# A change to a kernel

A Trainium2 kernel in raw Bass. Each change is traced through the code before it is run; then its result is given, and at the end why.

## The inputs

From the reference program:

~~~python
D_MODEL = 1024
BATCH = 1
SEQ = 512
DEPTH = 1
D_MIX = D_MODEL
EPS = 1e-6
ROPE_THETA = 10000.0
MLA_HEADS = 8
MLA_QK_NOPE = 64
MLA_QK_ROPE = 32
MLA_QK_DIM = MLA_QK_NOPE + MLA_QK_ROPE
MLA_V_DIM = 64
MLA_Q_RANK = 256
MLA_KV_RANK = 128
MLA_WIDTH = MLA_HEADS * MLA_V_DIM
ATTN_BLOCK = 128
RET_HEADS = 8
RET_HEAD_DIM = 64
RET_WIDTH = RET_HEADS * RET_HEAD_DIM
RET_CHUNK = 128
IN_SPLITS = (
    MLA_Q_RANK,
    MLA_KV_RANK,
    MLA_QK_ROPE,
    RET_WIDTH, RET_WIDTH, RET_WIDTH, RET_WIDTH,
)
IN_COLS = sum(IN_SPLITS)
PEER_HEADS = 8
PEER_N_KEYS = 128
PEER_N_EXPERTS = PEER_N_KEYS * PEER_N_KEYS
PEER_KEY_DIM = 256
PEER_HALF = PEER_KEY_DIM // 2
PEER_TOPK = 16
PEER_TOKEN_BLOCK = 128
DEPTH_2 = 2
N_MIXERS = 4
NORM_EPS = 1e-6
HEAD_DIM = 64
NEG_INF = -1e30
POOL_WINDOWS = (2, 4, 8, 16)
POOL_GROUP = D_MODEL // len(POOL_WINDOWS)
DIFF_HEADS = D_MODEL // (2 * HEAD_DIM)
DIFF_SUBLN_EPS = 1e-5
Q_BLOCK = 128
LRU_WIDTH = D_MODEL
LRU_BLOCKS = D_MODEL // HEAD_DIM
def setup_inputs(seed=0):
    out = dict(first_inputs(seed))
    for name, value in second_inputs(seed + 1).items():
        if name != "x":
            out[name + "_2"] = value
    return out
def setup_inputs(seed=0):
    import zlib
    import numpy as np
    out = dict(_drawn_inputs(seed))
    spreads = {}
    factors = {'g_q_norm': 8.0,
     'g_kv_norm': 3.652,
     'g_ret_norm': 11.146,
     'diff_lam_q1_2': 3.364,
     'ffn_conv_b_2': 4.471,
     'g_norm2': 4.142,
     'diff_lam_k2_2': 2.808}
    for name, (base, spread) in spreads.items():
        noise = np.random.default_rng([zlib.crc32(name.encode()), seed]).standard_normal(out[name].shape)
        drawn = base * np.exp(spread * noise) if base else spread * noise
        out[name] = jnp.asarray(drawn.astype(out[name].dtype))
    for name, factor in factors.items():
        out[name] = (out[name] * factor).astype(out[name].dtype)
    return out
~~~

## The kernel

This version passes the check below. Parts that the changes do not touch are left out, as marked.

~~~python
from contextlib import ExitStack
import numpy as np
import concourse.bass as bass
from concourse import mybir
F32 = mybir.dt.float32
F32R = mybir.dt.float32r
I32 = mybir.dt.int32
U32 = mybir.dt.uint32
ACT = mybir.ActivationFunctionType
ALU = mybir.AluOpType
AX = mybir.AxisListType.X
P = 128
D, T = 1024, 512
KT, TT = D // P, T // P
EPS = 1e-6
ROPE_THETA = 10000.0
MLA_H, NOPE, ROPE, MLA_V, Q_RANK = 8, 64, 32, 64, 256
MLA_QK = NOPE + ROPE
RET_H, RET_D = 8, 64
PEER_H, PEER_KEYS, TOPK = 8, 128, 16
N_EXP = PEER_KEYS * PEER_KEYS
DIFF_H, HD = 8, 64
# ... lines 23 to 30 left out
CHUNK, STAGES, SLOTS = 2048, 2, 4
C_LAT, C_KV, C_RQK, C_RG, C_RV = 0, 1, 2, 6, 8
C_UQ, C_UKV, C_OUT, C_QUERY, C_PEER = 10, 11, 12, 16, 24
# ... lines 34 to 47 left out
ONES, IDENT, SWAP64, SWAP96, BLOCKMEAN, CAUSAL, IOTA = range(7)
NTAB = 7
TB = 32
SP = 128
# ... lines 52 to 67 left out
        self.eng, self.sem, self.n = eng, sem, 0
# ... lines 69 to 72 left out
def build(nc, A, O):
    out = O.get("out")
    with ExitStack() as ctx:
        def sb(name, shape, dt=F32, scope=ctx):
            return scope.enter_context(nc.sbuf_tensor("sb_" + name, shape, dt))
        def sem(name):
            return ctx.enter_context(nc.semaphore(name))
        def sems(stage, *names):
            return {n: sem(stage + "_" + n) for n in names}
# ... lines 82 to 84 left out
        stage = [sb(f"stage{i}", [P, CHUNK]) for i in range(STAGES)]
# ... lines 86 to 88 left out
        tab = sb("tab", [P, NTAB, P])
# ... lines 90 to 93 left out
        scr = sb("scr", [P, 9, T])
# ... lines 95 to 100 left out
        sc = small[:, 8:8 + KT]
        ps = ctx.enter_context(nc.psum_tensor("ps", [P, 8, T], F32))
        def col(name, i=0, n=1):
            o, m = VEC[name]
            assert i + n <= m
            return vec[:, o + i:o + i + n]
        with ExitStack() as s1:
            ada = [sb(f"ada{i}", [P, CHUNK], scope=s1) for i in range(4)]
            ada_sum1 = sb("ada_sum1", [P, CHUNK], scope=s1)
# ... lines 110 to 127 stand in the diff
        with ExitStack() as s4:
            fromsel = sb("fromsel", [P, 3, TD], scope=s4)
            ga = [sb(f"ga{i}", [P, 2, TD], scope=s4) for i in range(2)]
            rows = [sb(f"rows{i}", [P, D], scope=s4) for i in range(2)]
            tok = sb("tok", [P, D], scope=s4)
# ... lines 133 to 135 left out
            with ExitStack() as s5:
# ... lines 137 to 166 left out
        both = tab[:, IDENT, :] if SLOT_GROUPS == 1 else sinkv[:, 0:SP]
        PAD = 8
# ... lines 169 to 172 left out
        with ExitStack() as s9:
            dqk = sb("dqk", [P, 16, T], scope=s9)
            dv = sb("dv", [P, TT, D], scope=s9)
            rope_d = sb("rope_d", [P, 2, T], scope=s9)
            dsw = sb("dsw", [P, 2, T], scope=s9)
        with ExitStack() as s10:
# ... lines 179 to 185 left out
            lastH, lastL = (sb(n, [P, T], F32R, scope=s10) for n in ("lastH", "lastL"))
        wd = A["w_scratch"]
        gd = A["g_scratch"]
# ... lines 189 to 194 stand in the diff
        w_begun = sem("w_begun")
        s_ada = sems("ada", "silu", "exp", "summed", "cols", "mod")
        s_norm = sems("norm", "diag", "spread", "sq", "sum", "rec", "root", "xr", "t", "hi", "lo")
        NORMS = (("norm1", KT, 1), ("normq", 2, 1), ("normkv", 1, 1), ("norm2", KT, 1), ("final1", KT, 0),
                 ("mix0", KT, 0), ("ffn0", KT, 1), ("mix1", KT, 1), ("ffn1", KT, 1), ("final2", KT, 0))
        NORM_GAIN = {"normq": "g_q", "normkv": "g_kv", "final1": "g_final", "mix0": "mix0", "ffn0": "ffn0",
                     "mix1": "mix1", "ffn1": "ffn1", "final2": "final"}
        COLUMN = ('norm1', 'norm2', 'mix1', 'final2')
        RUNNING = ('norm2', 'ffn1', 'mix1', 'final2')
# ... lines 204 to 210 stand in the diff
            for t in range(TT):
                m = pe.matmul(ps[:, bank + t, 0:weights.shape[1]], sq[:, t * P:(t + 1) * P], weights, start=first,
                              stop=last)
            return m
        FOLDED = ("ffn0", "mix1", "ffn1")
# ... lines 216 to 222 stand in the diff
                if n == name:
                    return at
                if n == "mix0" and what in ("sq", "sum"):
                    continue
                if what in ("rec", "root"):
                    at += 1
                elif what == "xr":
                    at += 0 if n in NORM_GAIN else tiles
                elif what == "t":
                    at += tiles if n in NORM_GAIN and n not in FOLDED else 0
                else:
                    at += tiles * split if what in ("hi", "lo") else tiles
        s_tab = sems("ropetab", "arg", "sin")
        s_turn = sems("turn", "proj", "copied", "perm", "roped")
        s_rp = sems("rproj", "proj", "gate", "value")
        s_rt = sems("ret", "scores", "decayed", "y", "ycopied", "ld0", "ld1", "ld2", "ld3")
        s_rn = sems("retn", "mean", "cent", "sq", "var", "rec", "root", "scaled", "spread", "gexp", "gated", "yn", "hi", "lo")
        s_mr = sems("mrope", "proj", "copied", "perm", "roped", "kr")
        s_mk = sems("mkv", "k", "kcopied", "v", "vcopied")
        s_ma = sems("mla", "scores", "negmax", "exp", "probs", "trans", "pt", "o", "hi", "lo")
        s_wo = sems("wout", "proj", "added")
        s_q = sems("query", "keys", "proj", "copied", "scores", "scopied", "top", "negbest", "gexp", "chosen",
                   "trans", "tcopied")
        s_w = sems("wbuild", "hits", "prod", "copied", "st0", "st1")
        s_u = sems("units", "a", "gelu", "st0", "st1")
        s_g = sems("rows", "tok", "copied", "at", "ld0", "ld1", "ld2", "ld3", "used", "gelu", "out")
        def row_landed(r, i=0, per=0):
            return 16 * (r // 4 + 1) + 4 * per * i
        s_e = sems("peer", "wg0", "wg1", "ga0", "ga1", "wa", "hi", "lo", "o", "added")
        s_p = sems("pool", "win", "proj", "added")
        s_f = sems("ffn", "proj", "conv", "gelu", "act", "hi", "lo", "o", "added")
# ... lines 254 to 260 left out
        def load(sp, c, src, c0=None):
# ... lines 262 to 297 left out
        def three(pe, dst, lh, ll, rh, rl, first, last, begins=False):
# ... lines 299 to 303 left out
        def product(pe, k, dst, cols, nkt, width, rH, rL, done, begins, arriving=None, inside=None):
# ... lines 305 to 328 left out
        def mla_bank(u):
            return (0, 1, 6, 7)[u % 4]
        def mla_row(u):
# ... lines 332 to 337 stand in the diff
            return t % 4
        def pair_columns(m):
            return sinkv[:, 22 - 2 * m:30 - 2 * m]
# ... lines 341 to 344 left out
        def _(sp):
            sp.dma_start(vec[:, :], A["vectors"]).then_inc(ld_const, 16)
            sp.dma_start(tab[:, :, :], A["tables"]).then_inc(ld_const, 16)
            sp.dma_start(xT[:, :, :], A["x_l"]).then_inc(ld_x, 16)
            for k in range(KT - 1):
                if k >= 4:
                    sp.wait_ge(s_ada["summed"], 2 * (k - 3))
                sp.dma_start(ada[k % 4][:, :], A["w_ada_l"][k]).then_inc(ld_ada[k % 4], 16)
            sp.wait_ge(s_ada["summed"], KT)
            for j in range(2):
                half = slice(j * D, (j + 1) * D)
                if j == 1:
                    sp.wait_ge(s_ada["summed"], KT + 2)
                sp.dma_start(ada[3][:, half], A["w_ada_l"][KT - 1][:, half]).then_inc(ld_ada[3 - 2 * j], 16)
# ... lines 359 to 362 left out
                         A["lams"].broadcast_to([P, 4 * HD])).then_inc(ld_const, 16)
            for k in range(8):
# ... lines 365 to 377 stand in the diff
            sp.dma_start(posi[:, :], A["positions_l"][:, T:2 * T].broadcast_to([P, T])).then_inc(ld_const, 16)
            load(sp, C_QUERY, A["w_query_l"][0])
# ... lines 380 to 454 left out
        def _(act):
            def norm(name, src, nkt, shifts=None, dstH=None, dstL=None, ready=None, mod_at=None,
                     late=None, pairs=False, squares=True, squared=None, beside=()):
                s = s_norm
                for k in range(nkt if squares else 0):
                    if ready:
                        act.wait_ge(ready[0], ready[1] + (k // 2 * 2 + 2 if pairs else k + 1))
                    if k >= 2 and name not in RUNNING:
                        act.wait_ge(s["sum"], n_at(name, "sum") + k - 1)
                    act.activation(square(k) if name in RUNNING else scr[:, k % 2, :], src(k),
                                   ACT.Square).then_inc(s["sq"], 1)
                    if name in FOLDED and not late:
                        act.activation(dstH[:, k, :], src(k), ACT.Identity,
                                       scale=col(NORM_GAIN[name], k)).then_inc(s["hi"], 1)
                if late:
                    act.wait_ge(*late)
                    for k in range(nkt):
                        act.activation(dstH[:, k, :], src(k), ACT.Identity,
                                       scale=col(NORM_GAIN[name], k)).then_inc(s["hi"], 1)
                if squared:
                    squared()
                if name == "mix1":
                    for c in beside:
                        split_hi_at(act, c)
                    beside = ()
                if name == "mix1":
                    return
                act.wait_ge(s["rec"], n_at(name, "rec") + 1)
                of, to = (colr[:, 1, :], colr[:, 2, :]) if name in COLUMN else (scr[:, 4, :], scr[:, 3, :])
                act.activation(to, of, ACT.Sqrt).then_inc(s["root"], 1)
                for c in beside:
                    split_hi_at(act, c)
                if mod_at:
                    act.wait_ge(s_ada["mod"], mod_at)
                if name in FOLDED:
                    return
                if name in NORM_GAIN:
                    for k in range(nkt if dstH is not None else 0):
                        act.wait_ge(s["t"], n_at(name, "t") + k + 1)
                        act.activation(dstH[:, k, :], norm_out(k), ACT.Copy).then_inc(s["hi"], 1)
                    return
                for k in range(nkt):
                    act.wait_ge(s["xr"], n_at(name, "xr") + k + 1)
                    act.activation(dstH[:, k, :], square(k), ACT.Identity, bias=shifts(k)).then_inc(s["hi"], 1)
            def rope_tables(n, tabs):
                for q in range(2):
                    act.wait_ge(s_tab["arg"], 2 * n + q + 1)
                    act.activation(tabs(q), tabs(q), ACT.Sin).then_inc(s_tab["sin"], 1)
            act.wait_ge(ld_const, 32)
            act.activation(sc1[:, :], col("c", 0, 8), ACT.Exp, scale=-1.0).then_inc(s_ada["exp"], 1)
            act.wait_ge(ld_x, 16)
            norm("norm1", lambda k: xT[:, k, :], KT, lambda k: mod[:, k:k + 1],
# ... lines 507 to 509 left out
            def load_decay(h):
                if h >= 4:
                    act.wait_ge(s_rt["decayed"], 2 * TT * (h // 2 - 1))
                act.dma_start(decay4[h % 4], A["decays"][h]).then_inc(s_rt[f"ld{h % 4}"], 16)
            act.wait_ge(s_norm["lo"], n_at("norm1", "lo") + KT)
            load_decay(0)
            load_decay(1)
            for t in range(4):
                n = P if t < 3 else MLA_QK
                act.wait_ge(s_turn["proj"], t + 1)
# ... lines 520 to 525 stand in the diff
                if t >= 2:
                    act.wait_ge(s_turn["roped"], 8 * late + t - 1)
                for q in range(4):
                    src, dst = slice(32 * (q ^ 1), 32 * (q ^ 1) + 32), slice(32 * q, 32 * q + 32)
                    op = act.activation(swapped(t, late)[dst, :], ps[src, bank, :], ACT.Copy)
                op.then_inc(s_turn["perm"], 1)
            for t in range(8):
                if t % 2 == 0:
                    split_hi_at(act, C_RQK + t // 2 + 2)
# ... lines 535 to 557 stand in the diff
                    load_decay(2 * m + 5)
# ... lines 559 to 564 stand in the diff
                act.wait_ge(s_rn["cent"], b + 1)
                act.activation(qk[:, 4 + 2 * b:6 + 2 * b, :], qk[:, 2 * b:2 * b + 2, :], ACT.Square
                               ).then_inc(s_rn["sq"], 1)
            act.wait_ge(s_rn["rec"], 1)
            act.activation(scr[0:RET_H, 3, :], scr[0:RET_H, 2, :], ACT.Sqrt).then_inc(s_rn["root"], 1)
# ... lines 570 to 579 stand in the diff
            split_hi_at(act, C_OUT)
            for h in range(MLA_H):
                act.wait_ge(s_mk["k"], h + 1)
                act.activation(kh[0:NOPE, h, :], ps[0:NOPE, h % 2, :], ACT.Copy).then_inc(s_mk["kcopied"], 1)
            split_hi_at(act, C_OUT + 1)
            def mla_pt(u):
                h, qt = u // TT, u % TT
                act.wait_ge(s_ma["trans"], u + 1)
                if u >= TT:
                    act.wait_ge(s_ma["o"], u - TT + 1)
                act.activation(scr[:, 2:2 + qt + 1, qt * P:(qt + 1) * P],
                               ps[:, 2 + u % 2, 0:(qt + 1) * P].rearrange("p (k n) -> p k n", n=P),
                               ACT.Copy).then_inc(s_ma["pt"], 1)
                if qt == 0 and h >= 1 and h % 2 == 0:
                    mla_hi(h // 2 - 1)
            def mla_hi(m):
                act.wait_ge(s_ma["o"], 2 * TT * (m + 1))
                act.activation(hH[:, m, :], ps[:, 4 + m % 2, :], ACT.Copy).then_inc(s_ma["hi"], 1)
            for u in range(MLA_H * TT):
# ... lines 599 to 604 left out
                act.activation(scr[:, mla_row(u), 0:n], ps[:, mla_bank(u), 0:n], ACT.Exp, bias=stats[:, 1, u:u + 1],
                               scale=MLA_QK ** -0.5, accum_out=stats[:, 2, u:u + 1]).then_inc(s_ma["exp"], 1)
# ... lines 607 to 610 left out
            def out_squares(name, c, at):
                split_hi_at(act, c + 2)
                split_hi_at(act, c + 3)
                for k in range(KT):
                    act.wait_ge(s_wo["added"], at + k + 1)
                    act.activation(square(k), xT[:, k, :], ACT.Square).then_inc(s_norm["sq"], 1)
# ... lines 617 to 817 left out
        def _(dve):
# ... lines 819 to 825 left out
            def refine(var, first, tmp, root):
                chain(dve.tensor_tensor(tmp, var, first, ALU.mult))
                chain(dve.scalar_tensor_tensor(tmp, tmp, -0.5, first, ALU.mult, ALU.mult))
                chain(dve.scalar_tensor_tensor(root, tmp, 1.5, first, ALU.add, ALU.mult))
# ... lines 830 to 852 left out
                dve.tensor_tensor(square(0), square(0), square(k), ALU.add).then_inc(s_norm["sum"], 1)
# ... lines 854 to 861 left out
            def norm(name, src, nkt, dst=None, dstL=None, dstH=None, gains=None, shifts=None):
                s = s_norm
                if name in FOLDED:
                    for k in range(nkt):
                        folded_low(name, src, k, dstL, dstH)
                    norm_root(name, nkt)
                    return
                norm_root(name, nkt)
                root = ps[:, column_banks(name)[1], :] if name in COLUMN else scr[:, 6, :]
                if name in COLUMN:
                    dve.wait_ge(s["spread"], {"norm1": 1, "norm2": 2, "final2": 6}[name])
                if name in NORM_GAIN:
                    for k in range(nkt):
                        if dst is None and k >= 4:
                            dve.wait_ge(s["lo"], n_at(name, "lo") + k - 3)
                        dve.scalar_tensor_tensor(norm_out(k) if dst is None else dst(k), src(k),
                                                 col(NORM_GAIN[name], k), root, ALU.mult,
                                                 ALU.mult).then_inc(s["t"], 1)
                    return
                scale_rows(name, src, range(nkt), gains, dstL, dstH, shifts)
            def scale_row(name, src, k, gains):
                root = ps[:, column_banks(name)[1], :]
# ... lines 884 to 898 left out
            def rope_args(n, tabs, positions, inv, temps=(5, 6), parts=(0, 1)):
                two_pi = 2.0 * np.pi
                hi = float(np.float32(6.28125))
                mid = float(np.float32(two_pi - hi))
                mid = float((np.float32(mid).view(np.uint32) & np.uint32(0xFFFFF000)).view(np.float32))
                lo = float(np.float32(two_pi - hi - mid))
# ... lines 905 to 918 left out
            def rope_sign(n, tabs, sign):
                dve.wait_ge(s_tab["sin"], 2 * n + 2)
                chain(dve.tensor_scalar(tabs(1), tabs(1), sign, None, ALU.mult))
# ... lines 922 to 943 left out
            for k in range(KT):
                if k % 2 == 0:
                    dve.wait_ge(ld_ada[k // 2], 16)
                ada_part(k, ada_sum1[:, D:2 * D], k + 1, k == 0)
            for k in range(1, KT):
                if k < KT - 1 and (k % 2 == 0 or k == 1):
                    dve.wait_ge(ld_ada[k // 2], 32)
                if k == KT - 1:
                    dve.wait_ge(ld_ada[1], 48)
# ... lines 953 to 955 left out
                if k == 3:
                    dve.wait_ge(s_ada["cols"], 1)
                    dve.tensor_tensor(mod[:, 8:16], ps[:, 1, 0:8], col("b_ada", 8, 8), ALU.add).then_inc(s_ada["mod"], 1)
                    dve.wait_ge(s_ada["mod"], 1)
                    gain(gain1, mod[:, 8:16], "g_norm1")
            norm1 = ("norm1", lambda k: xT[:, k, :])
            dve.wait_ge(s_ada["mod"], 2)
# ... lines 963 to 965 left out
            dve.wait_ge(s_ada["cols"], 2)
            chain(dve.tensor_tensor(mod[:, 0:8], ps[:, 2, 0:8], col("b_ada", 0, 8), ALU.add))
            split_lo_at(dve, 0)
            dve.wait_ge(s_ada["cols"], 3)
            dve.tensor_tensor(mod[:, 0:8], ps[:, 0, 0:8], mod[:, 0:8], ALU.add).then_inc(s_ada["mod"], 1)
            dve.wait_ge(s_ada["mod"], 3)
# ... lines 972 to 974 left out
            dve.wait_ge(ld_const, 64)
            dve.wait_ge(s_norm["lo"], n_at("norm1", "lo") + KT)
# ... lines 977 to 982 stand in the diff
                dve.wait_ge(s_turn["copied"], 4 + t + 1)
# ... lines 984 to 1018 stand in the diff
                if w >= 2:
                    dve.wait_ge(s_rt["y"], 2 * (w - 1))
                for half in range(2):
                    h = 2 * m + half
                    dve.wait_ge(s_rt["scores"], 2 * w + half + 1)
# ... lines 1024 to 1030 stand in the diff
                    dve.tensor_tensor(rg[:, 2 * b:2 * b + 2, :], rg[:, 2 * b:2 * b + 2, :], gate,
                                      ALU.mult).then_inc(s_rn["gated"], 1)
            dve.wait_ge(s_ada["cols"], 7)
            dve.tensor_tensor(mod[:, 16:48], ps[:, 3, 16:48], col("b_ada", 16, 32), ALU.add).then_inc(s_ada["mod"], 1)
            dve.wait_ge(s_ada["mod"], 4)
            gain(gain2, mod[:, 32:40], "g_norm2")
            for b in range(2):
                y = qk[:, 2 * b:2 * b + 2, :]
                dve.wait_ge(s_rn["mean"], 2 * b + 2)
                dve.tensor_tensor(y, y, ps[:, 6 * b:6 * b + 2, :], ALU.subtract).then_inc(s_rn["cent"], 1)
            chain(dve.tensor_copy(decay[0][0:RET_H, :].rearrange("p (h n) -> p h n", n=RET_D),
                                  tab[0:RET_H, IDENT, 0:RET_H].unsqueeze(2).broadcast_to([RET_H, RET_H, RET_D])))
            for m in range(4):
                dve.wait_ge(s_rn["sq"], m // 2 + 1)
                op = dve.scalar_tensor_tensor(qk[:, m, :], qk[:, m, :], col("g_ret", m), rg[:, m, :], ALU.mult, ALU.mult)
            chain(op)
            var, recip, root, scale = (scr[0:RET_H, q, :] for q in (1, 2, 3, 4))
            dve.wait_ge(s_rn["var"], 1)
            chain(dve.tensor_scalar(var, ps[0:RET_H, 2, :], EPS, None, ALU.add))
            dve.reciprocal(recip, var).then_inc(s_rn["rec"], 1)
            dve.wait_ge(s_rn["root"], 1)
            chain(dve.tensor_tensor(scale, var, root, ALU.mult))
            chain(dve.scalar_tensor_tensor(scale, scale, -0.5, root, ALU.mult, ALU.mult))
            dve.scalar_tensor_tensor(scale, scale, 1.5, root, ALU.add, ALU.mult).then_inc(s_rn["scaled"], 1)
            for m in range(4):
                dve.wait_ge(s_rn["spread"], m + 1)
                dve.tensor_tensor(qk[:, m, :], qk[:, m, :], ps[:, (0, 1, 6, 7)[m], :], ALU.mult).then_inc(s_rn["yn"], 1)
            mla_tabs = lambda q: scr[:, 7 + q, :]
            dve.wait_ge(s_mr["perm"], 1)
            rope(lat[0:MLA_QK, 3, :], ps[0:MLA_QK, 2, :], mla_tabs, MLA_QK, s_mr["kr"])
            dve.wait_ge(s_mr["kr"], 1)
            for h in range(MLA_H):
                dve.tensor_copy(kh[NOPE:MLA_QK, h, :], lat[NOPE:MLA_QK, 3, :]).then_inc(s_mr["kr"], 1)
            for h in range(MLA_H):
                dve.wait_ge(s_mr["perm"], h + 2)
                rope(qh[0:MLA_QK, h, :], ps[0:MLA_QK, 2 + (h + 1) % 2, :], mla_tabs, MLA_QK, s_mr["roped"])
                dve.wait_ge(s_mr["roped"], h + 1)
            split_lo_at(dve, C_OUT)
            for tt in range(TT):
                dve.wait_ge(s_mk["v"], tt + 1)
                dve.wait_ge(s_mr["kr"], MLA_H + 1)
                dve.tensor_copy(lat[:, tt, :], ps[:, 4 + tt % 2, :]).then_inc(s_mk["vcopied"], 1)
            split_lo_at(dve, C_OUT + 1)
            def mla_probs(u):
                n = (u % TT + 1) * P
                dve.wait_ge(s_ma["exp"], u + 1)
                chain(dve.reciprocal(stats[:, 3, u:u + 1], stats[:, 2, u:u + 1]))
# ... lines 1078 to 1081 left out
            def mla_low(m):
                dve.wait_ge(s_ma["hi"], m + 1)
                dve.tensor_tensor(hL[:, m, :], ps[:, 4 + m % 2, :], hH[:, m, :], ALU.subtract).then_inc(s_ma["lo"], 1)
# ... lines 1085 to 1343 left out
            for g, w in enumerate(WINDOWS):
# ... lines 1345 to 1354 left out
                total, h0 = a[:, :, PAD:PAD + T], h2[:, :, PAD:PAD + T]
                chain(dve.scalar_tensor_tensor(window(g), total, 1.0 / w, h0, ALU.mult, ALU.subtract))
                rec = edges(recips[:, g:g + 1, :]).broadcast_to([P, 2, 2, PAD])
# ... lines 1358 to 1446 left out
            root = ps[:, column_banks("mix1")[1], :].unsqueeze(1).broadcast_to([P, 2, T])
# ... lines 1448 to 1493 left out
            var, recip, root, scale = (scr[0:DIFF_H, q, :] for q in (2, 0, 1, 4))
            dve.wait_ge(s_dn["sum"], 1)
            dve.wait_ge(s_dn["eps"], 1)
            chain(dve.scalar_tensor_tensor(var, ps[0:DIFF_H, 0, :], 1.0 / P, scr[0:DIFF_H, 5, :], ALU.mult, ALU.add))
            dve.reciprocal(recip, var).then_inc(s_dn["rec"], 1)
            dve.wait_ge(s_dn["root"], 1)
# ... lines 1500 to 1503 left out
            for h in range(DIFF_H):
                dve.wait_ge(s_dn["spread"], h + 1)
                dve.scalar_tensor_tensor(dqk[:, h, :], dqk[:, h, :], col("subln"), ps[:, h % 4, :], ALU.mult,
                                         ALU.mult).then_inc(s_dn["yn"], 1)
            for k in range(4):
                split_lo_at(dve, C_WO + k + 2)
                for j in range(2):
# ... lines 1511 to 1513 left out
                    if t >= 2:
                        running_sum("ffn1", t - 1)
            running_sum("ffn1", KT - 1)
            dve.wait_ge(s_wo["added"], KT + KT)
            norm("ffn1", lambda k: xT[:, k, :], KT, dstL=hL, dstH=hH)
            ffn_vector(1, C_FFN2)
            last_adds(1, lambda d: running_sum("final2", d) if d >= 1 else None)
            norm("final2", lambda k: xT[:, k, :], KT, dst=lambda k: xT[:, k, :])
        @block.gpsimd
        def _(pool):
            def norm_low(name, nkt, dstH, dstL, src=None):
                for k in range(nkt):
# ... lines 1526 to 1536 stand in the diff
                    pool.wait_ge(s_g["used"], r - 3)
                pool.indirect_dma_start(rows[r % 4][:, :], None, A["u_rows" if r < ROUNDS else "v_rows"],
                                        bass.IndirectOffsetOnAxis(ap=row_at[:, r % ROUNDS:r % ROUNDS + 1], axis=0)
                                        ).then_inc(s_g[f"ld{r % 4}"], 16)
            for h in range(DIFF_H):
                pool.wait_ge(s_dn["hi"], h + 1)
                pool.tensor_tensor(hL[:, h, :], dqk[:, h, :], hH[:, h, :], ALU.subtract).then_inc(s_dn["lo"], 1)
        @block.tensor
        def _(pe):
            def norm(name, nkt):
                s = s_norm
                if name in RUNNING:
                    pe.wait_ge(s["sum"], n_at(name, "sum") + nkt - 1)
                    if name == "mix1":
                        for t in range(TT):
                            m = pe.matmul(ps[:, 0, t:t + 1], square(0)[:, t * P:(t + 1) * P], tab[:, ONES, 0:1],
                                          start=True, stop=True)
                    elif name in COLUMN:
                        m = token_sums(pe, column_banks(name)[0], square(0), tab[:, ONES, 0:1], True, True)
                    else:
                        m = pe.matmul(ps[:, norm_bank(name), :], tab[:, ONES, :], square(0), start=True, stop=True)
                    m.then_inc(s["sum"], 1)
                    return
                for k in range(nkt):
                    pe.wait_ge(s["sq"], n_at(name, "sq") + k + 1)
                    if name in COLUMN:
                        token_sums(pe, column_banks(name)[0], scr[:, k % 2, :], tab[:, ONES, 0:1], k == 0, k == nkt - 1
                                   ).then_inc(s["sum"], 1)
                        continue
                    pe.matmul(ps[:, norm_bank(name), :], tab[:, ONES, :], scr[:, k % 2, :], start=k == 0,
                              stop=k == nkt - 1).then_inc(s["sum"], 1)
# ... lines 1568 to 1574 left out
            def pair(k, dsts, done, arriving):
                wh = wH[k % SLOTS][:, :].rearrange("p (k n) -> p k n", k=KT)
                wl = wL[k % SLOTS][:, :].rearrange("p (k n) -> p k n", k=KT)
                for q in range(KT):
                    pe.wait_ge(*arriving(q))
                    for j in range(2):
                        cols = slice(j * P, (j + 1) * P)
# ... lines 1582 to 1587 left out
            def mod_cols(bank, first, weights, n):
                for f in range(n):
                    m = pe.matmul(ps[:, bank, first + f:first + f + 1], weights[:, f * P:(f + 1) * P],
                                  tab[:, ONES, 0:1], start=True, stop=True)
                m.then_inc(s_ada["cols"], 1)
            pe.wait_ge(ld_const, 32)
            norm("norm1", KT)
            pe.wait_ge(s_ada["summed"], KT)
            mod_cols(1, 0, ada_sum1[:, D:2 * D], KT)
            pe.wait_ge(ld_ada[0], 32)
            for f in range(KT):
                m = pe.matmul(ps[:, 2, f:f + 1], ada[0][:, f * P:(f + 1) * P], sc[:, 0:1], start=True, stop=True)
            m.then_inc(s_ada["cols"], 1)
            spread_root("norm1", scr[:, 6, :], 6, 1)
            pe.wait_ge(s_ada["summed"], ADA1)
            mod_cols(0, 0, ada_sum1[:, 0:D], KT)
            pe.wait_ge(s_ada["mod"], 3)
            for t in range(4):
                if t % 2 == 0:
                    chunk(C_LAT + t // 2)
                if t < 2:
                    if t == 0:
                        pair(C_LAT, (ps[:, 0, :], ps[:, 1, :]), s_turn["proj"], halves_of("norm1"))
                else:
                    n = P if t == 2 else MLA_QK
                    product(pe, C_KV, ps[0:n, t, :], slice((t - 2) * P, (t - 2) * P + n), KT, 224, hH, hL,
                            s_turn["proj"], t == 2)
            for t in range(8):
                if t % 2 == 0:
                    chunk(C_RQK + t // 2)
                if t >= 4:
                    pe.wait_ge(s_turn["perm"], t - 3)
# ... lines 1620 to 1626 stand in the diff
                if t >= 2:
                    pe.wait_ge(s_rp["gate"], t - 1)
# ... lines 1629 to 1635 stand in the diff
                    chunk(c)
                if j >= 2:
                    pe.wait_ge(s_rp["value"], j - 1)
# ... lines 1639 to 1645 left out
            pe.wait_ge(s_turn["roped"], 8)
            pe.wait_ge(s_rp["gate"], 4)
            pe.wait_ge(s_rp["value"], 8)
            def ret_y(w):
# ... lines 1650 to 1652 left out
                    pe.wait_ge(s_rt["ycopied"], m - 1)
                for half in range(2):
                    h, rows = 2 * m + half, slice(half * RET_D, (half + 1) * RET_D)
# ... lines 1656 to 1664 stand in the diff
                    pe.wait_ge(s_rt["decayed"], 2 * (w - 1))
                for half in range(2):
# ... lines 1667 to 1678 stand in the diff
                          stop=True).then_inc(s_rn["mean"], 1)
            for m in range(4):
                pe.wait_ge(s_rn["sq"], m // 2 + 1)
                last = pe.matmul(ps[0:RET_H, 2, :], pair_columns(m), qk[:, 4 + m, :], start=m == 0, stop=m == 3)
            last.then_inc(s_rn["var"], 1)
            pe.wait_ge(s_rn["scaled"], 1)
            for m in range(4):
                pe.matmul(ps[:, (0, 1, 6, 7)[m], :], pair_rows(m), scr[0:RET_H, 4, :], start=True,
                          stop=True).then_inc(s_rn["spread"], 1)
            pe.wait_ge(s_turn["copied"], 4)
            pe.wait_ge(s_rn["rec"], 1)
            pe.matmul(ps[0:MLA_QK, 2, :], tab[0:MLA_QK, SWAP96, 0:MLA_QK], lat[0:MLA_QK, 3, :], start=True,
                      stop=True).then_inc(s_mr["perm"], 1)
            pe.wait_ge(s_norm["lo"], n_at("normkv", "lo") + 1)
            chunk(C_UQ)
            for h in range(MLA_H + 1):
                if h < MLA_H:
                    if h >= 2:
                        pe.wait_ge(s_mr["copied"], h - 1)
                    product(pe, C_UQ, ps[0:MLA_QK, h % 2, :], slice(h * MLA_QK, (h + 1) * MLA_QK), 2,
                            MLA_H * MLA_QK, qnH, qnL, s_mr["proj"], h == 0)
                if h >= 1:
                    pe.wait_ge(s_mr["copied"], h)
                    if h == 2:
                        pe.wait_ge(s_mr["kr"], 1)
                    if h >= 3:
                        pe.wait_ge(s_mr["roped"], h - 2)
                    pe.matmul(ps[0:MLA_QK, 2 + h % 2, :], tab[0:MLA_QK, SWAP96, 0:MLA_QK], qh[0:MLA_QK, h - 1, :],
                              start=True, stop=True).then_inc(s_mr["perm"], 1)
            chunk(C_UKV)
            for h in range(MLA_H):
                if h >= 2:
                    pe.wait_ge(s_mk["kcopied"], h - 1)
                product(pe, C_UKV, ps[:, h % 2, :], slice(h * P, (h + 1) * P), 1, MLA_H * P, kvH, kvL, s_mk["k"],
# ... lines 1713 to 1715 left out
            for tt in range(TT):
# ... lines 1717 to 1719 left out
                dst = ps[:, 4 + tt % 2, :].rearrange("p (h n) -> p h n", n=MLA_V)
                three(pe, dst, kvH[:, 0, rows], kvL[:, 0, rows], vh, vl, True, True).then_inc(s_mk["v"], 1)
            pe.wait_ge(s_mr["roped"], MLA_H)
            pe.wait_ge(s_mr["kr"], MLA_H + 1)
            pe.wait_ge(s_mk["kcopied"], MLA_H)
# ... lines 1725 to 1791 left out
            for k in range(KT):
                for g in range(SLOT_GROUPS):
                    dst = ps[g * SP:(g + 1) * SP, 6 + k // 4, k % 4 * P:(k % 4 + 1) * P]
# ... lines 1795 to 1891 left out
            def ffn_pe(l, c, s0, i=0, has_a=True, has_o=True, up=None, down=None):
# ... lines 1893 to 1904 left out
                if has_o:
# ... lines 1906 to 1909 left out
                    for d in range(KT):
                        if s0 > 1 or d >= 4:
                            pe.wait_ge(s["added"], f_at(l, "added") + KT * (s0 - 1) + d - 3 + 2 * KT * i)
                        cols = slice(d * P, (d + 1) * P)
                        three(pe, ps[:, 4 + d % 4, :], wH[k % SLOTS][:, cols], wL[k % SLOTS][:, cols], faH[par][:, :],
                              faL[par][:, :], True, True, d == 0).then_inc(s["o"], 1)
            def last_downs(l, c):
# ... lines 1917 to 1921 left out
                for n, d in steps:
# ... lines 1923 to 1930 left out
                    cols = slice(d * P, (d + 1) * P)
# ... lines 1932 to 2039 left out
def constants():
# ... lines 2041 to 2046 left out
    sign96 = np.where((p - NOPE) % 32 < 16, -1, 1).astype(np.float32)
# ... lines 2048 to 2068 left out
def layout(inputs):
    g = {k: np.asarray(v) for k, v in inputs.items()}
    def cols(v):
# ... lines 2072 to 2139 left out
~~~

## The check

Each version is built for the chip and then run in the instruction-level simulator with its race detector on. The run must end, and the outputs must be finite and agree with the reference within bounds. A version can fail by a data race, a semaphore race, a deadlock, NaN or inf, wrong values, a read of memory that it has not written, or a refusal by the build. The simulator fills memory that was never written with NaN and refuses most reads of bytes that still belong to an earlier tile. The race detector takes semaphore waits and drains, with what follows from them, as order. Queue order serves between TensorE's matmuls and transposes, except in the row-tile case below; on another engine it does not order a compute instruction's write after an earlier compute instruction's read, whatever the distance. It also counts as data races, when nothing orders them, two engines on one PSUM bank and 32-partition quadrant, reads included; two matmuls from different row tiles of one tiling mode into one bank and quadrant; and two Pool instructions in which different Q7 cores both read or both write the same 16 partitions, the cores being counted from each operand's start partition. A wait on an engine's compute instruction covers its earlier compute instructions. Most reads of SBUF or PSUM bytes last written under another tensor's name are refused, padding included.

## Change 1, to the kernel above

~~~diff
--- before.py
+++ after.py
@@ -110,18 +110,21 @@
             sc1 = sb("sc1", [P, KT], scope=s1)
         lat_scope = ExitStack()
         lat = sb("lat", [P, 4, T], scope=lat_scope)
+        with ExitStack() as sa:
+            late = [sb(f"late{i}", [P, D], scope=sa) for i in range(2)]
+            ada_sum = [sb("ada_sum3", [P, D], scope=sa)]
+        qnH = sb("qnH", [P, 2, T], F32R, scope=lat_scope)
+        qnL = sb("qnL", [P, 2, T], F32R, scope=lat_scope)
+        kvH = sb("kvH", [P, 1, T], F32R, scope=lat_scope)
+        kvL = sb("kvL", [P, 1, T], F32R, scope=lat_scope)
         with ExitStack() as s2:
             qk = sb("qk", [P, 8, T], scope=s2)
             rv = sb("rv", [P, TT, RET_H * RET_D], scope=s2)
             rg = sb("rg", [P, 4, T], scope=s2)
             rope_r = sb("rope_r", [P, 2, T], scope=s2)
             decay = [sb(f"decay{i}", [P, T], scope=s2) for i in range(2)]
-            ada_sum = [sb(f"ada_sum{i + 2}", [P, D], scope=s2) for i in range(2)]
+            ada_sum = [sb("ada_sum2", [P, D], scope=s2)] + ada_sum
         with ExitStack() as s3:
-            qnH = sb("qnH", [P, 2, T], F32R, scope=s3)
-            qnL = sb("qnL", [P, 2, T], F32R, scope=s3)
-            kvH = sb("kvH", [P, 1, T], F32R, scope=s3)
-            kvL = sb("kvL", [P, 1, T], F32R, scope=s3)
             qh = sb("qh", [P, MLA_H, T], scope=s3)
             kh = sb("kh", [P, MLA_H, T], scope=s3)
         lat_scope.close()
@@ -189,6 +192,7 @@
         ld_const = sem("ld_const")
         ld_x = sem("ld_x")
         ld_ada = [sem(f"ld_ada{i}") for i in range(4)]
+        ld_late = [sem(f"ld_late{i}") for i in range(2)]
         ld_stage = [sem(f"ld_stage{i}") for i in range(STAGES)]
         w_hi = sem("w_hi")
         w_split = sem("w_split")
@@ -204,7 +208,7 @@
         def square(k):
             return scr[:, (5, 0, 1, 2, 3, 4, 7, 8)[k], :]
         ADA1 = 2 * KT - 1
-        ADA_LANDED = (2, 3)
+        LATE = 4 * KT
         def column_banks(name):
             return {"final2": (0, 1), "mix1": (0, 1)}.get(name, (4, 6))
         def token_sums(pe, bank, sq, weights, first, last):
@@ -216,7 +220,7 @@
         def norm_out(k):
             return scr[:, (7, 8, 0, 1)[k % 4], :]
         def norm_bank(name):
-            return 3 if name in ("mix1", "ffn1") else 0 if name in ("final1", "final2") else 7
+            return 6 if name == "normkv" else 3 if name in ("mix1", "ffn1") else 0 if name in ("final1", "final2") else 7
         def n_at(name, what):
             at = 0
             for n, tiles, split in NORMS:
@@ -332,6 +336,8 @@
             return (0, 1, 6, 7)[u % 4]
         def swapped(t, late):
             return dsw[:, t % 2, :] if late else scr[:, 3 + t % 2, :]
+        def latent_square(k):
+            return scr[:, (1, 2, 7)[k], :]
         def turn_bank(t, late):
             if late:
                 return 4 + t if t < 4 else (t + 2) % 4
@@ -365,13 +371,6 @@
                 load(sp, 2 + k, A["w_ret_l"][k])
             load(sp, C_UQ, A["w_uq_l"])
             load(sp, C_UKV, A["w_ukv_l"])
-            for r in range(16):
-                if r < 2:
-                    sp.wait_ge(w_split, C_UQ + r + 1)
-                else:
-                    sp.wait_ge(s_ada["summed"], ADA1 + 2 * (r - 1))
-                sp.dma_start(stage[r % 2][:, :], A["w_ada_l"][KT + r]).then_inc(ld_ada[r % 2], 16)
-            sp.wait_ge(s_ada["summed"], ADA1 + 32)
             for k in range(4):
                 load(sp, C_OUT + k, A["w_out_l"][k])
             sp.wait_ge(s_tab["arg"], 3)
@@ -520,6 +519,9 @@
                 act.activation(lat[0:n, t, :], ps[0:n, t, :], ACT.Copy).then_inc(s_turn["copied"], 1)
                 if t == 1:
                     split_hi_at(act, 3)
+            act.wait_ge(s_turn["copied"], 4)
+            for k in range(3):
+                act.activation(latent_square(k), lat[:, k, :], ACT.Square).then_inc(s_norm["sq"], 1)
             rope_tables(0, lambda q: rope_r[:, q, :])
             def swap_halves(t, late):
                 bank = turn_bank(t, late)
@@ -535,23 +537,29 @@
                 act.wait_ge(s_turn["proj"], 4 + t + 1)
                 act.activation(qk[:, t, :], ps[:, turn_bank(t, False), :], ACT.Copy).then_inc(s_turn["copied"], 1)
                 swap_halves(t, False)
-            act.wait_ge(s_turn["roped"], 8)
-            load_decay(2)
-            load_decay(3)
-            act.wait_ge(s_turn["copied"], 4)
-            norm("normq", lambda k: lat[:, k, :], 2)
+                if t == 6:
+                    for q in range(2):
+                        act.wait_ge(s_norm["rec"], n_at("normq", "rec") + q + 1)
+                        act.activation(scr[:, 7 + q, :], scr[:, 7 + q, :], ACT.Sqrt).then_inc(s_norm["root"], 1)
             for t in range(4):
                 if t % 2 == 0:
                     split_hi_at(act, C_RG + t // 2 + 2)
                 act.wait_ge(s_rp["proj"], t + 1)
                 act.activation(rg[:, t, :], ps[:, t % 2, :], ACT.Copy).then_inc(s_rp["gate"], 1)
-            norm("normkv", lambda k: lat[:, 2, :], 1, squared=lambda: rope_tables(1, lambda q: scr[:, 7 + q, :]))
+                if t == 1:
+                    act.wait_ge(s_turn["roped"], 8)
+                    load_decay(2)
+                    load_decay(3)
+            rope_tables(1, lambda q: scr[:, 7 + q, :])
             split_hi_at(act, C_RV + 2)
             split_hi_at(act, C_RV + 3)
             act.wait_ge(s_rp["gate"], 4)
             act.wait_ge(s_norm["t"], n_at("normkv", "t") + 1)
             act.wait_ge(s_rp["proj"], 12)
             act.activation(gate, rg[:, 0:2, :], ACT.Sigmoid).then_inc(s_rn["gexp"], 1)
+            act.wait_ge(s_ada["summed"], ADA1 + LATE)
+            for k in range(2):
+                act.activation(qnH[:, k, :], lat[:, k, :], ACT.Copy).then_inc(s_norm["hi"], 1)
             for m in range(4):
                 if m < 2:
                     load_decay(2 * m + 4)
@@ -559,6 +567,8 @@
                 act.wait_ge(s_rt["y"], 2 * TT * (m + 1))
                 act.activation(qk[:, m, :], ps[:, 4 + m % 2, :], ACT.Copy).then_inc(s_rt["ycopied"], 1)
                 if m == 0:
+                    act.wait_ge(s_ada["cols"], 7)
+                    act.activation(kvH[:, 0, :], lat[:, 2, :], ACT.Copy).then_inc(s_norm["hi"], 1)
                     act.wait_ge(s_rn["gated"], 1)
                     act.activation(gate, rg[:, 2:4, :], ACT.Sigmoid).then_inc(s_rn["gexp"], 1)
             for b in range(2):
@@ -570,10 +580,6 @@
             for m in range(4):
                 act.wait_ge(s_rn["yn"], m + 1)
                 act.activation(hH[:, 4 + m, :], qk[:, m, :], ACT.Copy).then_inc(s_rn["hi"], 1)
-            act.wait_ge(s_rn["lo"], 4)
-            for k in range(2):
-                act.activation(qnH[:, k, :], lat[:, k, :], ACT.Copy).then_inc(s_norm["hi"], 1)
-            act.activation(kvH[:, 0, :], lat[:, 2, :], ACT.Copy).then_inc(s_norm["hi"], 1)
             for h in range(MLA_H):
                 act.wait_ge(s_mr["proj"], h + 1)
                 act.activation(qh[0:MLA_QK, h, :], ps[0:MLA_QK, h % 2, :], ACT.Copy).then_inc(s_mr["copied"], 1)
@@ -977,6 +983,18 @@
             rope_args(0, lambda q: rope_r[:, q, :], posi[:, :], col("inv64"))
             split_lo_at(dve, 3)
             rope_sign(0, lambda q: rope_r[:, q, :], col("sign64"))
+            def late_sum(n):
+                g, k = n // KT, n % KT
+                dve.wait_ge(ld_late[n % 2], 16 * (n // 2 + 1))
+                if g >= 2 and k == 0:
+                    dve.wait_ge(s_ada["cols"], g + 2)
+                total, w = ada_sum[g % 2][:, :], late[n % 2][:, :]
+                if k == 0:
+                    op = dve.tensor_scalar(total, w, sc[:, 0:1], None, ALU.mult)
+                else:
+                    op = dve.scalar_tensor_tensor(total, w, sc[:, k:k + 1], total, ALU.mult, ALU.add)
+                op.then_inc(s_ada["summed"], 1)
+                dve.wait_ge(s_ada["summed"], ADA1 + n + 1)
             for t in range(8):
                 if t % 2 == 0:
                     split_lo_at(dve, C_RQK + t // 2 + 2)
@@ -984,35 +1002,37 @@
                 dve.wait_ge(s_turn["perm"], t + 1)
                 rope(qk[:, t, :], swapped(t, False), lambda q: rope_r[:, q, :], P, s_turn["roped"])
                 dve.wait_ge(s_turn["roped"], t + 1)
-            norm("normq", lambda k: lat[:, k, :], 2, dst=lambda k: lat[:, k, :])
+                late_sum(t)
+                if t == 3:
+                    dve.wait_ge(s_norm["sum"], n_at("normkv", "sum") + 1)
+                    for q, (name, nkt) in enumerate((("normq", 2), ("normkv", 1))):
+                        op = dve.tensor_scalar(scr[:, 1 + q, :], ps[:, norm_bank(name), :], 1.0 / (nkt * P), EPS,
+                                               ALU.mult, ALU.add)
+                    chain(op)
+                    for q in range(2):
+                        dve.reciprocal(scr[:, 7 + q, :], scr[:, 1 + q, :]).then_inc(s_norm["rec"], 1)
             split_lo_at(dve, C_RG + 2)
+            dve.wait_ge(s_norm["root"], n_at("normkv", "root") + 1)
+            for name, k0, k1, q in (("normq", 0, 2, 0), ("normkv", 2, 3, 1)):
+                refine(scr[:, 1 + q, :], scr[:, 7 + q, :], scr[:, 5, :], scr[:, 6, :])
+                for k in range(k0, k1):
+                    dve.scalar_tensor_tensor(lat[:, k, :], lat[:, k, :], col(NORM_GAIN[name], k - k0), scr[:, 6, :],
+                                             ALU.mult, ALU.mult).then_inc(s_norm["t"], 1)
             split_lo_at(dve, C_RG + 3)
+            for n in range(8, 16):
+                late_sum(n)
             rope_args(1, lambda q: scr[:, 7 + q, :], posi[:, :], col("inv96"))
-            norm("normkv", lambda k: lat[:, 2, :], 1, dst=lambda k: lat[:, 2, :])
-            rope_sign(1, lambda q: scr[:, 7 + q, :], col("sign96"))
             chain(dve.memset(sinkv[:, 16:30], 0.0))
             chain(dve.tensor_copy(sinkv[:, 22:24], tab[:, BLOCKMEAN, 0:P:RET_D]))
             for j in range(8):
                 c, tt = j // TT, j % TT
                 dve.wait_ge(s_rp["proj"], 4 + j + 1)
                 dve.tensor_copy(rv[:, tt, c * 256:(c + 1) * 256], ps[:, 4 + j % 2, 0:256]).then_inc(s_rp["value"], 1)
+                late_sum(16 + 2 * j)
+                late_sum(17 + 2 * j)
+            rope_sign(1, lambda q: scr[:, 7 + q, :], col("sign96"))
             split_lo_at(dve, C_RV + 2)
             split_lo_at(dve, C_RV + 3)
-            def ada_chunk(r):
-                dve.wait_ge(ld_ada[r % 2], 16 * (ADA_LANDED[r % 2] + r // 2 + 1))
-                if r % 4 == 0 and r >= 8:
-                    dve.wait_ge(s_ada["cols"], r // 4 + 2)
-                total = ada_sum[r // 4 % 2]
-                for j in range(2):
-                    k = 2 * (r % 4) + j
-                    w = stage[r % 2][:, j * D:(j + 1) * D]
-                    if k == 0:
-                        op = dve.tensor_scalar(total[:, :], w, sc[:, 0:1], None, ALU.mult)
-                    else:
-                        op = dve.scalar_tensor_tensor(total[:, :], w, sc[:, k:k + 1], total[:, :], ALU.mult,
-                                                      ALU.add)
-                    op.then_inc(s_ada["summed"], 1)
-                    dve.wait_ge(s_ada["summed"], ADA1 + 2 * r + j + 1)
             for w in range(RET_H // 2 * TT):
                 m, J = w // TT, w % TT
                 n = T - P * J
@@ -1024,7 +1044,6 @@
                     dve.wait_ge(s_rt[f"ld{h % 4}"], 16 * (h // 4 + 1))
                     dve.tensor_tensor(scr[:, 1 + 2 * (w % 2) + half, 0:n], ps[:, ret_bank(w, half), 0:n],
                                       decay4[h % 4][:, 0:n], ALU.mult).then_inc(s_rt["decayed"], 1)
-                ada_chunk(w)
                 if w in (4, 8):
                     b = w // 4 - 1
                     dve.wait_ge(s_rn["gexp"], b + 1)
@@ -1526,11 +1545,15 @@
                     pool.wait_ge(s_norm["hi"], n_at(name, "hi") + k + 1)
                     pool.tensor_tensor(dstL[:, k, :], norm_out(k) if src is None else src(k), dstH[:, k, :],
                                        ALU.subtract).then_inc(s_norm["lo"], 1)
+            for n in range(LATE):
+                pool.wait_ge(s_ada["summed"], ADA1 + max(0, n - 1))
+                pool.dma_start(late[n % 2][:, :], A["w_ada_l"][KT + n // 2][:, n % 2 * D:(n % 2 + 1) * D]
+                               ).then_inc(ld_late[n % 2], 16)
+            norm_low("normq", 2, qnH, qnL, lambda k: lat[:, k, :])
+            norm_low("normkv", 1, kvH, kvL, lambda k: lat[:, 2, :])
             for m in range(4):
                 pool.wait_ge(s_rn["hi"], m + 1)
                 pool.tensor_tensor(hL[:, 4 + m, :], qk[:, m, :], hH[:, 4 + m, :], ALU.subtract).then_inc(s_rn["lo"], 1)
-            norm_low("normq", 2, qnH, qnL, lambda k: lat[:, k, :])
-            norm_low("normkv", 1, kvH, kvL, lambda k: lat[:, 2, :])
             pool.wait_ge(s_g["at"], 1)
             for r in range(2 * ROUNDS):
                 if r >= 4:
@@ -1620,7 +1643,14 @@
                 else:
                     pe.wait_ge(s_turn["copied"], t + 1)
                 tile(C_RQK + t // 2, t % 2, ps[:, turn_bank(t, False), :], s_turn["proj"])
-            norm("normq", 2)
+                if t == 1:
+                    for k in range(3):
+                        pe.wait_ge(s_norm["sq"], n_at("normq", "sq") + k + 1)
+                        pe.matmul(ps[:, norm_bank("normq" if k < 2 else "normkv"), :], tab[:, ONES, :],
+                                  latent_square(k), start=k != 1, stop=k != 0).then_inc(s_norm["sum"], 1)
+            def late_mod(g):
+                pe.wait_ge(s_ada["summed"], ADA1 + 8 * (g + 1))
+                mod_cols(3, 16 + 8 * g, ada_sum[g % 2], 8)
             for t in range(4):
                 if t % 2 == 0:
                     chunk(C_RG + t // 2)
@@ -1629,7 +1659,10 @@
                 else:
                     pe.wait_ge(s_turn["perm"], 4 + t + 1)
                 tile(C_RG + t // 2, t % 2, ps[:, t % 2, :], s_rp["proj"])
-            norm("normkv", 1)
+                if t == 1:
+                    pe.wait_ge(s_turn["perm"], 8)
+                    late_mod(0)
+            late_mod(1)
             for j in range(8):
                 c, tt = C_RV + j // TT, j % TT
                 if tt == 0:
@@ -1656,9 +1689,6 @@
                     pe.matmul(ps[rows, 4 + m % 2, J * P:T], rv[:, J, h * RET_D:(h + 1) * RET_D],
                               scr[:, 1 + 2 * (w % 2) + half, 0:T - J * P], start=J == 0,
                               stop=J == TT - 1).then_inc(s_rt["y"], 1)
-            def late_mod(g):
-                pe.wait_ge(s_ada["summed"], ADA1 + 8 * (g + 1))
-                mod_cols(3, 16 + 8 * g, ada_sum[g % 2], 8)
             for w in range(RET_H // 2 * TT):
                 m, J = w // TT, w % TT
                 if w >= 2:
@@ -1667,12 +1697,11 @@
                     rows = slice(half * RET_D, (half + 1) * RET_D)
                     pe.matmul(ps[:, ret_bank(w, half), 0:T - J * P], qk[rows, 4 + m, J * P:(J + 1) * P],
                               qk[rows, m, J * P:T], start=True, stop=True).then_inc(s_rt["scores"], 1)
-                if w >= 6 and w % 4 == 2:
-                    late_mod((w - 6) // 4)
+                if w in (1, 3):
+                    late_mod(2 + w // 2)
                 if w >= 1:
                     ret_y(w - 1)
             ret_y(RET_H // 2 * TT - 1)
-            late_mod(3)
             for m in range(4):
                 pe.wait_ge(s_rt["ycopied"], m + 1)
                 pe.matmul(ps[:, (0, 1, 6, 7)[m], :], tab[:, BLOCKMEAN, :], qk[:, m, :], start=True,
~~~

### Trace

1. Hunks in order.
 - Allocation: `late0`, `late1`, `ada_sum3` in a short scope; then `qnH/qnL/kvH/kvL` in `lat_scope`; `ada_sum2` in s2.
 - `ld_late`; `LATE = 32`; normkv sums move to bank 6; `latent_square` is scr 1, 2, 7.
 - SP: the 16 ada loads through `stage` and their waits go.
 - ACT: latent squares earlier; two Sqrt at t == 6; decay loads 2 and 3 moved; qnH and kvH copies moved earlier; `act.wait_ge(s_rn["lo"], 4)` removed.
 - DVE: `late_sum` replaces `ada_chunk`; fused normq/normkv.
 - Pool: 32 DMAs, and `norm_low` for q and kv now stands before the retention lows.
 - PE: latent sums at t == 1; `late_mod` moved to the RG phase and to w = 1, 3.

2. Layout in KiB from the start of s1's region. ada0..3 take 0-32, `ada_sum1` 32-40. New: lat 0-8, late0 8-12, late1 12-16, ada_sum3 16-20. Scope `sa` closes, so qnH 8-12, qnL 12-16, kvH 16-18, kvL 18-20 take the same bytes. Then s2: qk 20-36, rv 36-44, rg 44-52, rope_r 52-56, decay 56-60, ada_sum2 60-64. s3: qh 20-36, kh 36-52. Before, qk stood at 8-24 and qh at 20-36. So qh[:, h] now has exactly the bytes of qk[:, h].

3. Space: is 8 KiB more too much? stage 16, wH and wL 64, tab 3.5, scr 18, and apparently xT 16, hH and hL 32 make about 149.5, before vec, posi and small tensors. Several declarations and later scopes are left out, so the total cannot be formed. This stays an open risk.

4. Late DMAs. n = 0 and 1 wait for summed 15, which is 8 + 7 DVE parts, so ada[1] has been read. n = 2 waits for 16 (sum 0 done), n = 31 for 45 (sum 29 done). The DVE waits ld_late 16 for n = 0 and 1, and 256 for n = 31. Group 2 waits cols 4 and group 3 waits cols 5. Three earlier `mod_cols` make `late_mod(0)` the fourth increment and `late_mod(1)` the fifth. Each sum waits for itself before the next, so these counts agree.

5. Does the index of `w_ada_l` match the old one? n = 2r + j gives g = n // 8 = r // 4 and k = 2(r % 4) + j, as the removed `ada_chunk` had it.

6. Latent norms. ACT squares follow `copied` 4; PE waits sq 1 to 3 past norm1. Starts are True, False, True, in banks 7, 7, 6. The DVE waits the third sum before reading both banks and before overwriting scr 1, 2, 7. rec and root rise by two, t by three, as `n_at` counts. In `refine`, the chained writes of scr 5 also cover the earlier reads of scr 6. Nothing is unordered there.

7. Gate and scr 5, 6: `rope_args(1)`, whose default temps are (5, 6), now comes after the t increments. If `gate` lies there (its definition is left out), is ACT early? It waits `s_rp["proj"]` 12; the j = 7 tile waits value 6, which the DVE increments after `rope_args(1)`. That orders it.

8. Bank 3: `turn_bank` gives t % 4, so RQK t = 7 uses bank 3. `late_mod(0)` waits `s_turn["perm"]` 8, after ACT's copy and swap of it. The DVE reads columns 16:48 after cols 7. `ret_bank` is left out, but the old code already kept results in bank 3 from w = 6 on.

9. Deadlock trial. PE's `late_mod(0)` needs sums 0-7, all in the DVE's RQK loop, which needs only perm and the Pool DMAs. `late_mod(1)` needs sums 8-15; before them the DVE needs the roots (ACT at t == 6) and chunk 9's hi, which ACT splits at RG t = 2 after proj 2 and roped 8. PE issues RG tiles 2 and 3 without that. Sums 16-31 go with j = 0..7, and proj waits only on values. No cycle appears.

10. qnH over late0: ACT waits summed 47, so all 32 sums are done. kvH over ada_sum3 waits cols 7, PE's last read. Pool's qnL and kvL follow the hi copies.

11. Removed SP waits. The posi reload was preceded by summed 47; `tab arg` 3 remains, and loads of C_OUT + k seem to wait on w_split as the others do (body left out). No failure is shown.

12. The removed ACT wait `s_rn["lo"]` 4 held back ACT until Pool had read qk[:, 0..3] with `pool.tensor_tensor(hL[:, 4 + m, :], qk[:, m, :], hH[:, 4 + m, :], ...)`. qnH no longer covers qk, but qh does. What now orders the qh writes after these reads?
 - ACT writes `qh[0:MLA_QK, h, :]` after `s_mr["proj"]` h + 1.
 - PE issues that product after `s_norm["lo"]` of normkv.
 - Pool formerly ran `norm_low` for normkv after the four retention lows, so that wait covered them. Now `norm_low` stands first, and the count is reached during the retention phase.
 - PE's other waits there include `s_rn["scaled"]`, `s_turn["copied"]` 4 and `s_rn["rec"]`; none of these comes from Pool's lows.

13. By hand for h = 0: ACT writes hH[:, 7] and increments hi to 4. Pool may be on m = 0..3, having only the hi waits. PE, after spread m = 3, does the SWAP96 matmul and the UQ products, and proj becomes 1. ACT copies into qh[:, 0], bytes of qk[:, 0], partitions 0-95. Pool's read of qk[:, 0] has no completion that ACT, PE or the DVE waits for before this copy. Could `product` or `chunk`, partly left out, supply it? Their visible arguments name weight chunks and `qnH, qnL`, not `s_rn["lo"]`. The DVE writes in `rope` on the same qh rows follow perm, and are equally unordered with Pool.

14. The DVE's own qk accesses are ordered: `yn` precedes hi, and PE's reads of qk[:, 4 + m] complete before `var`. Only Pool is left out, of the engines other than ACT.

15. Weighing: the missing order is structural, a Pool read against an ACT write on the same SBUF bytes, so a race detector working from waits should report it on any schedule. A space refusal would come first but cannot be established. If timing let ACT overwrite early, Pool would also meet another tensor's bytes, but the race is the more direct report. The forecast is a data race on qk/qh.

Verdict before the run: it fails with a data race (chance of passing: 7 in 100).

### Result

The version failed with a data race.

~~~text
PsumBankConflict: PSUM bank conflict (core 0): DVE READ(ps) and the earlier PE WRITE(ps) both use PSUM bank 0, partitions 0-31, and nothing orders them: the earlier instruction is PE instruction #751 and engine DVE is only synchronized with PE instructions through #741.
Prior Instruction I-9900 :  PE Matmult out=[dt.float32@ps_set:[[4096, 96], [1, 512]]] in=[dt.float32r@sb_qnH_set+512:[[1024, 128], [1, 512]], dt.float32r@sb_wH2_set+768:[[2048, 128], [1, 96]]] start_tensor_calc=False stop_tensor_calc=True tile_size=(128, 128) tile_position=(0, 0)  update:S[mrope_proj]++1
Current Instruction I-3119 : DVE TensorTensor wait:S[retn_spread]>=1 out=[dt.float32@sb_qk_set:[[4096, 128], [1, 512]]] in=[dt.float32@sb_qk_set:[[4096, 128], [1, 512]], dt.float32@ps_set:[[4096, 128], [1, 512]]] op=AluOpType.mult  update:S[retn_yn]++1
~~~

## Trying a fix

The DVE multiplies `qk[:, m, :]` by bank 0 after `retn_spread` 1, and PE's UQ product for h = 0 (`mrope_proj`) writes bank 0 with nothing ordering it after that read. #751 is that PE matmul; the DVE is synchronized only through #741. Formerly PE's wait for normkv's `lo` implied the chain `yn` 4, `s_rn["hi"]` 4, four retention lows, because Pool ran those lows first. Moving `norm_low` above them broke the chain. The visible waits `scaled`, `copied` and `rec` all precede `yn`. h = 1 repeats this in bank 1, and step 12's qk/qh overlap has the same missing edge. PE must wait for `s_rn["lo"]` 4 before UQ. A wait on `yn` would cover only the banks; the lows cover Pool's reads too.

~~~diff
--- before.py
+++ after.py
@@ -1720,4 +1720,5 @@
                       stop=True).then_inc(s_mr["perm"], 1)
             pe.wait_ge(s_norm["lo"], n_at("normkv", "lo") + 1)
+            pe.wait_ge(s_rn["lo"], 4)
             chunk(C_UQ)
             for h in range(MLA_H + 1):
~~~

The fourth low follows all four `hi`, hence all `yn` reads of banks 0 and 1, and Pool's reads of qk. The UQ writes and the qh copies and ropes behind them are then ordered. All four spreads are issued before the wait, and no retention low needs UQ, so no cycle arises. The first DVE writes to kh precede it, but rv and rg are already consumed. The remaining risk is a hidden later fault where lines are left out, such as removed SP waits. Chance of passing: 83 in 100.

The patched version passed the check.

The run confirms the added PE wait; the patched version was not run on a chip. It cures the bank fault and orders Pool's qk reads before the qh writes, giving up any overlap of UQ's first products with the retention lows. "PE must wait" is too strong: the banks need `yn`, and qh's first writers could wait for the lows. "Moving `norm_low` above them broke the chain" is only half of the cause: ACT's `kvH` copy also moved ahead of its `s_rn["yn"]` waits, and its `s_rn["lo"]` wait was deleted.

## Why change 1 failed

Before the change two things protected bank 0: ACT's `kvH` copy stood after the four `s_rn["yn"]` waits and `act.wait_ge(s_rn["lo"], 4)`, and Pool's `norm_low` stood after the retention lows. Either one put normkv's count behind the DVE multiply.

The rule is the check's bank rule: two engines on one PSUM bank and quadrant need an order. A chip can be harmed: by the Trainium skill's PSUM page, simultaneous access is a `PSUM_COLLISION` with wrong data, and a late DVE read would take the product instead of the spread.

The trace in hindsight. Right outcome, wrong cause: the message names a PSUM bank, not qk/qh. Step 12 came closest, seeing that the normkv count no longer covers the retention lows, but did not ask which banks that wait guarded.

- Step 14, "Only Pool is left out", holds for the other engines' accesses to the qk bytes it speaks of, but nothing orders ACT's hi copies of qk[:, 0] and qk[:, 1] before its own writes of qh[:, 0] and qh[:, 1]; the DVE multiply that increments `yn` also reads the spread's bank, and the step does not look at that read.
- Step 4, "Three earlier `mod_cols`": two calls and one plain loop make the three increments.
- Step 9, "needs only perm and the Pool DMAs": the DVE's RQK loop also waits `s_turn["copied"]` and, at t == 3, the third latent sum. Its "proj waits only on values" omits the `chunk(c)` calls. Neither omission makes a deadlock, since the patched version has the same waits.

The qk/qh race of steps 12 and 13 follows from the printed lines, provided that the left-out parts of `chunk` and `product` hold no wait for a retention low, but it was not reported. In the patched version PE's wait stands before the UQ products, and the qh writes follow those. Step 3's space doubt is settled: the patched version was built and ran. Steps 3, 7, 8, 9, 11 and 13 rested partly on left-out lines.

To carry over. When work is moved ahead of a wait that another engine reached through a chain of counts, list every SBUF range and every PSUM bank that the old chain kept apart, and check each next access to those ranges and banks, reads included.
